# A change to a kernel

A Trainium2 kernel in raw Bass for eight cores. Each change is traced through the code before it is run; then its result is given, and at the end why.

## The inputs

From the reference program:

~~~python
D_MODEL = 2048
BATCH = 16
SEQ = 256
DEPTH = 1
DEC_BATCH = 4
DEC_SEQ = 2048
PAST_LEN = 512
GRID_W = 64
N_HEADS_A = 16
HEAD_DIM_A = 64
WIDTH_A = N_HEADS_A * HEAD_DIM_A
NA_ROWS = 8
NA_COLS = 16
N_GROUPS_B = 8
GROUP_DIM_B = 128
WIDTH_B = N_GROUPS_B * GROUP_DIM_B
CHUNK = 128
MIX_WIDTH = WIDTH_A + WIDTH_B
IN_WIDTH = 3 * WIDTH_A + 2 * WIDTH_B
D_FF = 5632
N_MOD = 9
EPS = 1e-6
Q_BLOCK = 128
NEG_INF = -1e30
def setup_inputs(seed: int = 0) -> dict:
    key = jax.random.key(seed)
    ks = jax.random.split(key, 26)
    f32 = jnp.float32
    D, L = D_MODEL, DEPTH
    def nrm(k, shape, s):
        return jax.random.normal(k, shape, f32) * s
    def gain(k, shape):
        return 1.0 + 0.01 * jax.random.normal(k, shape, f32)
    return {
        "x_prompt": nrm(ks[0], (BATCH, SEQ, D), 1.0),
        "x_sample": nrm(ks[1], (DEC_BATCH, DEC_SEQ, D), 1.0),
        "cache_k": nrm(ks[2], (DEC_BATCH, L, PAST_LEN, N_HEADS_A, HEAD_DIM_A), 1.0),
        "cache_v": nrm(ks[3], (DEC_BATCH, L, PAST_LEN, N_HEADS_A, HEAD_DIM_A), 1.0),
        "c": nrm(ks[4], (DEC_BATCH, D), 1.0),
        "c_ctx": nrm(ks[5], (D,), 1.0),
        "w_ada": nrm(ks[6], (L, D, N_MOD * D), 0.1 * D ** -0.5),
        "b_ada": nrm(ks[7], (L, N_MOD * D), 0.01),
        "ffn1_norm": gain(ks[8], (L, D)),
        "ffn1_w_gate": nrm(ks[9], (L, D, D_FF), D ** -0.5),
        "ffn1_w_up": nrm(ks[10], (L, D, D_FF), D ** -0.5),
        "ffn1_w_down": nrm(ks[11], (L, D_FF, D), D_FF ** -0.5),
        "mix_norm": gain(ks[12], (L, D)),
        "w_in": nrm(ks[13], (L, D, IN_WIDTH), D ** -0.5),
        "rpb": nrm(ks[14], (L, N_HEADS_A, 2 * NA_ROWS - 1, 2 * NA_COLS - 1), 0.1),
        "gmlp_norm": gain(ks[15], (L, WIDTH_B)),
        "w_s": nrm(ks[16], (L, N_GROUPS_B, CHUNK, CHUNK), CHUNK ** -0.5),
        "b_s": gain(ks[17], (L, N_GROUPS_B, CHUNK)),
        "out_norm_a": gain(ks[18], (L, WIDTH_A)),
        "out_norm_b": gain(ks[19], (L, WIDTH_B)),
        "w_out": nrm(ks[20], (L, MIX_WIDTH, D), MIX_WIDTH ** -0.5),
        "ffn2_norm": gain(ks[21], (L, D)),
        "ffn2_w_gate": nrm(ks[22], (L, D, D_FF), D ** -0.5),
        "ffn2_w_up": nrm(ks[23], (L, D, D_FF), D ** -0.5),
        "ffn2_w_down": nrm(ks[24], (L, D_FF, D), D_FF ** -0.5),
        "final_norm": gain(ks[25], (D,)),
    }
~~~

## The kernel

This version passes the check below. Parts that the changes do not touch are left out, as marked.

~~~python
import contextlib
import numpy as np
import concourse.bass as bass
import concourse.mybir as mybir
from concourse.bass_utils import run_bass_kernel_spmd
F32 = mybir.dt.float32
BF16 = mybir.dt.bfloat16
AF = mybir.ActivationFunctionType
ALU = mybir.AluOpType
AX = mybir.AxisListType
D = 2048
DFF = 5632
NFG = 22
# ... lines 14 to 37 left out
    def up(self, key):
        self.value += self.step
        self.at[key] = self.value
        return self.sem, self.step
# ... lines 42 to 57 left out
    def wait_ge(self, sig, key):
        value = 1 if self.first else sig.at[key]
        if self.first or self.met.get(sig, 0) < value:
            self.met[sig] = value
            self.h.wait_ge(sig.sem, value)
class Group:
    pass
def weave(main, *sides):
    state = [[gen, start, start, every, 0] for gen, start, every in sides]
    m = 0
    for _ in main:
        for s in state:
            while s[0] is not None and s[1] <= m:
                if next(s[0], "end") == "end":
                    s[0] = None
                s[4] += 1
                s[1] = s[2] + s[4] * s[3]
        m += 1
    for s in state:
        if s[0] is not None:
            for _ in s[0]:
                pass
# ... lines 80 to 82 left out
def ffn_order(nunits, lead):
    done = 0
# ... lines 85 to 133 left out
def mixin_plan(g):
# ... lines 135 to 140 left out
    def add(kind, **kw):
# ... lines 142 to 173 left out
        ev.bank = g.turn_bank % 8
# ... lines 175 to 179 left out
        elif kind in ("u", "vg"):
            free[ev.bank] = [("mx_ev_act", (ev.i, "cp"))]
        elif kind == "gs":
            free[ev.bank] = [("n_rstd", ("ms", 1, g.tiles_own.index(ev.tile)))]
# ... lines 184 to 253 left out
class Builder:
# ... lines 255 to 296 left out
    def f32(self, kb, n):
        off = int(kb * 256)
        assert off * 4 == kb * 1024 and off + n <= WORDS, (kb, n)
        return self.arena[:, off:off + n]
# ... lines 301 to 304 left out
    def bank(self, b, n=512):
        return self.ps[:, b * 512:b * 512 + n]
# ... lines 307 to 312 left out
    def site(self, name, sq, rstd, ntmp, Dn):
        z = Group()
# ... lines 315 to 320 stand in the diff
        self.ident = f32(0, 128)
        self.onesb = b16(0.5, 128)
        self.modT = f32(0.75, 288).rearrange("p (s m) -> p s m", s=2)
        self.coef = f32(1.875, 160).rearrange("p (s k c) -> p s k c", s=2, k=5)
        self.gains_t = f32(2.5, 64).rearrange("p (k c) -> p k c", k=4)
# ... lines 326 to 331 stand in the diff
        self.sq4 = [b16(H0 + 32 + 4 * k, 2048).rearrange("p (r t) -> p r t", r=4) for k in range(2)]
        self.xSH = f32(X0, 16 * 1280).rearrange("p (c t) -> p c t", c=16)
# ... lines 334 to 347 left out
        self.psq = b16(T0 + 8, 512).rearrange("p (c t) -> p c t", c=4)
        self.n2 = self.site("n2", [b16(T0 + k, 512) for k in range(4)],
# ... lines 350 to 355 stand in the diff
        g = self.GS = Group()
        g.name, g.isS, g.nsub_all, g.nts = "S", True, 10, 8
        g.tiles_all, g.tiles_own = self.sh, self.sh[:2]
        g.hsub = lambda dc, ts: hS[ts // 4][:, dc, (ts % 4) * 128:(ts % 4 + 1) * 128]
        g.n = self.n2
# ... lines 361 to 382 left out
        self.p1 = self.site("p1", None, [self.rstdP], [f32(72, 512), f32(82, 512)], D)
        self.p1.sets = (0, 0)
# ... lines 385 to 389 left out
        self.F1P.fin, self.F1P.fin_banks, self.F1P.sites = self.p2, (6,), ("p1",)
# ... lines 391 to 432 left out
        self.s2 = [self.tile("s%d" % k, 1, 512, lambda dc, k=k: self.xS2[:, dc, 512 * k:512 * k + 512],
                             lambda dc, k=k: h2[k][:, dc, :], 512 * k) for k in range(2)]
# ... lines 435 to 440 stand in the diff
        self.tp2 = self.tile("p", 0, 512, lambda dc: xP2[dc // 8][:, dc % 8, :], lambda dc: hP2[:, dc, :])
# ... lines 442 to 447 stand in the diff
        self.rstd4 = [f32(T0 + 10 + 0.125 * k, 4) for k in range(3)]
        self.fgain = f32(4, 2048)
        self.ostage = [f32(kb, 2048) for kb in [12, 20, 28] * 3 + [G0, G0 + 8, G0 + 16]]
    def ffn(self, name, which, tiles, gkb, akb, weights, gk, mode, lead):
        F = Group()
        F.name, F.which, F.tiles, F.weights, F.gk, F.mode, F.lead = name, which, tiles, weights, gk, mode, lead
        F.units = [(fg, t) for fg in range(NFG) for t in range(len(tiles))]
        F.wg = [self.b16(gkb + 4 * k, 2048).rearrange("p (c f) -> p c f", c=16) for k in range(3)]
        F.wu = [self.b16(gkb + 12 + 4 * k, 2048).rearrange("p (c f) -> p c f", c=16) for k in range(3)]
        F.wd = [self.b16(WD0 + 8 * k, 4096).rearrange("p (fc d) -> p fc d", fc=2) for k in range(2)]
        F.sg = self.f32(akb, 512)
        F.actb = [self.b16(akb + 2 + 2 * k, 1024).rearrange("p (fc t) -> p fc t", fc=2) for k in range(3)]
        F.fin = None
# ... lines 461 to 464 left out
            self.arena = es.enter_context(nc.sbuf_tensor("arena", [128, WORDS], F32))
# ... lines 466 to 486 left out
    def sp_program(self, e):
        S = self.S
# ... lines 489 to 499 left out
        for k in range(2):
            e.wait_ge(S("n_tmp"), ("n2", "s%d" % k, 15))
            e.h.dma_start(out=self.xscr[:, :, 512 * k:512 * k + 512], in_=self.xSH[:, :, 512 * k:512 * k + 512]).then_inc(
                *S("xs_out%d" % k, True).up("all"))
        e.wait_ge(S("n_tmp"), ("n2", "s2", 15))
# ... lines 505 to 509 left out
        e.wait_ge(S("n_h"), ("n2", "s2", 15))
# ... lines 511 to 517 left out
        e.wait_ge(S("mx_mm"), ("S", g.plan[-1].i))
        for k in range(4):
            e.h.dma_start(out=self.xP1[:, 4 * k:4 * k + 4, :], in_=self.xpscr[:, 4 * k:4 * k + 4, :]).then_inc(*S("xp_in%d" % k, True).up("p1"))
# ... lines 521 to 532 left out
        for ev in g.stores:
            e.wait_ge(S("mx_ev_" + ev.st), ("P", ev.i, "st"))
# ... lines 535 to 540 left out
        e.wait_ge(S("gm_out"), ("P", 3, 1, 0))
        e.wait_ge(S("mx_mm"), ("P", g.plan[-1].i))
# ... lines 543 to 548 left out
        e.wait_ge(S("fu_mm"), ("f2", len(self.F2.units) - 3, 1))
# ... lines 550 to 560 left out
    def sp_ph(self, e, k):
        S = self.S
        if k < 2:
            e.wait_ge(S("gv_vn"), ("S", 3))
        else:
            e.wait_ge(S("n_tmp"), ("p1", "p", 2 * k - 3))
        e.h.dma_start(out=self.phst[k % 2], in_=self.xpscr[:, 2 * k:2 * k + 2, :]).then_inc(*S("ph_in%d" % (k % 2), True).up(k))
    def sp_xs(self, e, k):
        S = self.S
        e.h.dma_start(out=self.xS2[:, 2 * k:2 * k + 2, :], in_=self.xscr[:, 2 * k:2 * k + 2, :]).then_inc(*S("xs_in%d" % k, True).up("all"))
    def sp_eb(self, e, k):
        S = self.S
# ... lines 573 to 576 left out
    def sp_prompt_in(self, e):
        S = self.S
        e.wait_ge(S("n_h"), ("n1", "s2", 15))
        for k in range(9):
# ... lines 581 to 585 left out
            if k:
                ts, half = divmod(k - 1, 2)
                e.wait_ge(S("pp_ev_act"), k - 1)
                e.wait_ge(S("pp_ev_dve"), k - 1)
                e.h.dma_start(out=self.xpscr[:, half * 8:half * 8 + 8, ts * 128:(ts + 1) * 128], in_=self.pout).then_inc(*S("pp_out", True).up(k - 1))
        e.wait_ge(S("pp_out", True), 7)
    def pool_program(self, e):
        S = self.S
        F = self.F1S
# ... lines 595 to 610 left out
        for si in range(5, 20):
            self.pool_slab(e, g, si)
            if si == 5:
                e.wait_ge(S("xs_out0", True), "all")
                e.wait_ge(S("xs_out1", True), "all")
                e.wait_ge(S("n_tmp"), ("n2", "s2", 15))
                e.h.dma_start(out=g.wsT, in_=self.w_sT_s.rearrange("p (g i) -> p g i", g=8)).then_inc(*S("ws_S", True).up("all"))
        vlast = [ev.i for ev in g.plan if ev.kind == "v"][-1]
        F = self.F1P
        done = self.slab_done(g)
        e.wait_ge(S("mx_mm"), ("S", vlast))
        e.h.dma_start(out=self.cvb, in_=self.cv.rearrange("(s p) c -> p s c", p=128)).then_inc(*S("cv_in", True).up("all"))
        for which, k, slab in ((0, 0, 15), (0, 1, 15), (0, 2, 16), (1, 0, 16), (1, 1, 17), (1, 2, 17)):
            self.pool_gu(e, F, which, k, ("S", done[slab]))
        self.pool_wd(e, F, 0, ("S", done[18]))
        self.pool_wd(e, F, 1, ("S", done[19]))
        weave(self.pool_ffn(e, F, self.GP), (self.pool_prefetch(e), 312, 14))
        g = self.GP
        e.wait_ge(S("sa_pv"), NS - 1)
        e.h.dma_start(out=g.wsT, in_=self.w_sT.rearrange("p (g i) -> p g i", g=8)).then_inc(*S("ws_P", True).up("all"))
        for si in range(5, 20):
# ... lines 632 to 656 stand in the diff
    def pool_out(self, e, t):
        S = self.S
        e.wait_ge(S("fg_in", True), "all")
        for st in range(4):
            o = self.ostage[4 * t + st]
            for q in range(4):
                if YSIDE[16 * t + 4 * st + q] == "act":
# ... lines 664 to 669 stand in the diff
        done = {ev.si: ev.i for ev in g.plan if ev.last_of_slab and ev.si is not None}
        if g.isS:
            kb = [ev.i for ev in g.plan if ev.kind == "kb"][-1]
            done.update({si: kb for si in range(4)})
        else:
            done.update({0: 0, 1: 0})
        return done
    def pool_slab(self, e, g, si):
        S = self.S
        if si >= 5:
            e.wait_ge(S("mx_mm"), (g.name, self.slab_done(g)[si - 5]))
# ... lines 681 to 684 left out
    def pool_wo(self, e, j):
        S = self.S
        slot = self.wo_slot(j)
        e.h.dma_start(out=self.wo[slot], in_=self.w_out[j % 8].rearrange("p (c f) -> p c f", c=16)).then_inc(
            *S("sl_in%d" % slot, True).up(("o", j)))
    def pool_prefetch(self, e):
        S = self.S
# ... lines 692 to 697 left out
        S = self.S
# ... lines 699 to 712 left out
        S = self.S
# ... lines 714 to 720 left out
    def pool_gu(self, e, F, up, hc, after):
        S = self.S
        if after is not None:
            e.wait_ge(S("mx_mm"), after)
        dst = (F.wu if up else F.wg)[hc % 3]
        e.h.dma_start(out=dst, in_=F.weights[up][hc].rearrange("p (c f) -> p c f", c=16)).then_inc(
            *S("%s_w%s%d" % (F.name, "gu"[up], hc % 3), True).up(hc))
    def pool_wd(self, e, F, fg, after):
        S = self.S
        if after is not None:
            e.wait_ge(S("mx_mm"), after)
        e.h.dma_start(out=F.wd[fg % 2], in_=F.weights[2][fg].rearrange("p (fc d) -> p fc d", fc=2)).then_inc(
            *S("%s_wd%d" % (F.name, fg % 2), True).up(fg))
    def pool_ffn(self, e, F, nxt):
        S, f = self.S, F.name
        nt = len(F.tiles)
        for what, u, i in ffn_order(len(F.units), F.lead):
            if what == "mark":
# ... lines 739 to 744 stand in the diff
                e.wait_ge(S("fd_mm"), (f, u, 15))
                if fg + 2 < NFG:
                    self.pool_wd(e, F, fg + 2, None)
                elif nxt is not None:
                    self.pool_slab(e, nxt, fg + 2 - NFG + 3)
            elif what == "gu" and i % 16 == 15:
                for fc, up in ([(0, 0), (0, 1), (1, 0), (1, 1)] if u == 0 else [(i // 32, i // 16 % 2)]):
                    if u == 0 and i < 63:
                        continue
                    hc = 2 * fg + fc
                    if hc + 3 < 2 * NFG:
                        e.wait_ge(S("fu_mm" if up else "fg_mm"), (f, u, fc))
                        self.pool_gu(e, F, up, hc + 3, None)
    def pe_program(self, e):
        S = self.S
# ... lines 760 to 774 left out
        e.wait_ge(S("fd_acc"), ("f1s", len(self.F1S.units) - 1, 15))
        for t in range(3):
            e.wait_ge(S("n_rstd"), ("n2", "s%d" % t))
# ... lines 778 to 780 left out
        weave(self.pe_ffn(e, self.F1P), (self.pe_attn_s(e), 0, 1.75))
        e.wait_ge(S("fd_acc"), ("f1p", len(self.F1P.units) - 1, 15))
        e.wait_ge(S("n_rstd"), ("p2", "p"))
        e.wait_ge(S("n_rstd"), ("ms", 0, 0))
        e.wait_ge(S("n_rstd"), ("ms", 0, 1))
        self.pe_mixin(e, self.GP)
        self.pe_mixin_end(e, self.GP)
        weave(self.pe_mixout(e, "S", self.s2, self.ms, 0, self.s3, (2, 3)), (self.pe_attn_p(e), 0, 2.5))
        run(self.pe_mixout(e, "P", [self.tp2], self.mp, 8, self.p3, (5,)))
        e.wait_ge(S("mo_acc"), ("P", 15, 0))
# ... lines 791 to 797 stand in the diff
            for k in range(a, b):
                self.pe_ada(e, k)
            yield
    def pe_x_in(self, e, ts):
        S = self.S
        e.wait_ge(S("x_in%d" % (ts % 3), True), ts)
        for q in range(4):
            k = 4 * ts + q
            if XPREV[k] is not None:
# ... lines 807 to 811 left out
    def pe_norm1(self, e, t, groups):
        S = self.S
        e.wait_ge(S("c_ones"), "all")
        n = self.sh[t].n
        if t:
            e.wait_ge(S("n_rstd"), ("n1", "s%d" % (t - 1)))
        for gr in groups:
            e.wait_ge(S("n_sq"), ("n1", t, gr))
# ... lines 820 to 822 left out
            mm.then_inc(*S("n_sum").up(("n1", t, gr)))
    def pe_ada(self, e, a):
        S = self.S
# ... lines 826 to 828 left out
        if a in (8, 16, 24, 28, 32, 48):
            e.wait_ge(S("mod_ev"), (16 + {8: 0, 16: 4, 24: 8, 28: 12, 32: 14, 48: 16}[a], 1))
        j = ADA[a]
        for dc in range(16):
# ... lines 833 to 843 left out
    def pe_prompt_in(self, e):
        S = self.S
        for k in range(9):
# ... lines 847 to 851 left out
            if k:
                e.wait_ge(S("pp_ev_act"), k - 1)
                e.wait_ge(S("pp_ev_dve"), k - 1)
# ... lines 855 to 864 left out
    def pe_prompt_sum(self, e, k, part):
        S = self.S
        ts, half = divmod(k, 2)
        if k == 0 and part == 0:
            e.wait_ge(S("n_rstd"), ("n1", "s2"))
# ... lines 870 to 874 left out
    def pe_stat(self, e, z, t, dc, n, bank, first, stop):
        S = self.S
        k = z.at_pe
        z.at_pe += 1
# ... lines 879 to 884 stand in the diff
        z.at_pe += 1
        e.wait_ge(S("n_sq"), (z.name, t, dc))
        for st in range(4):
            mm = e.h.matmul(self.bank(4 + t % 2)[:, 4 * t + st:4 * t + st + 1], lhsT=z.sq[k % 4][:, st * 128:(st + 1) * 128],
                            rhs=self.onesb[:, 0:1], start=dc == 0 and st == 0, stop=dc == 15 and st == 3, skip_group_check=True)
        mm.then_inc(*S("n_sum").up((z.name, t, dc)))
    def pe_ffn(self, e, F):
        S, f = self.S, F.name
        units = F.units
        downs, late = [], []
        for what, u, i in ffn_order(len(units), F.lead):
# ... lines 896 to 898 left out
            fg, t = units[u]
            T = F.tiles[t]
            n = T.n
            if what == "gu":
# ... lines 903 to 924 left out
                continue
            k = len(downs)
            if i == 0:
                e.wait_ge(S("%s_wd%d" % (f, fg % 2), True), fg)
# ... lines 929 to 931 left out
            for fc in range(2):
                mm = e.h.matmul(self.bank(2 + k % 2, n), lhsT=F.wd[fg % 2][:, fc, i * 128:(i + 1) * 128],
                                rhs=F.actb[u % len(F.actb)][:, fc, 0:n], start=fc == 0, stop=fc == 1)
# ... lines 935 to 940 stand in the diff
        for t, i in late:
            self.pe_ffn_stat(e, F, t, i)
    def pe_ffn_stat(self, e, F, t, dc):
        S = self.S
        T = F.tiles[t]
        if F is self.F2:
# ... lines 947 to 959 stand in the diff
            if ev.kind == "kb":
                T = ev.tile
                for dc in range(16):
                    e.wait_ge(S("n_h"), (g.n.name, T.name, dc))
                    for b in range(8):
                        si = b // 2
                        if dc == 0:
                            e.wait_ge(S("sl_in%d" % si, True), (nm, si))
                            for name, key in ev.prevs[b] or []:
                                e.wait_ge(S(name), (nm,) + key)
                        mm = e.h.matmul(self.bank(b, T.n), lhsT=g.slots[si][:, dc, (b % 2) * 128:(b % 2 + 1) * 128], rhs=T.h(dc),
                                        start=dc == 0, stop=dc == 15)
                mm.then_inc(*S("mx_mm").up((nm, ev.i)))
# ... lines 973 to 975 left out
            if ev.kind == "kc":
# ... lines 977 to 982 left out
                mm.then_inc(*S("mx_mm").up((nm, ev.i)))
                continue
            for name, key in ev.prev or []:
                e.wait_ge(S(name), key if name in ("gm_add", "n_rstd") else (nm,) + key)
            if ev.kind == "gs":
                t = g.tiles_own.index(ev.tile)
                for k in range(8):
                    e.wait_ge(S("n_sq"), ("ms", 1, t, k))
                    mm = e.h.matmul(self.bank(ev.bank), lhsT=self.onesb, rhs=self.gsq[k], start=k == 0, stop=k == 7)
                mm.then_inc(*S("n_sum").up(("ms", 1, t)))
                continue
            if ev.kind == "kx":
# ... lines 995 to 998 left out
                mm.then_inc(*S("mx_mm").up((nm, ev.i)))
                continue
            if ev.kind == "ck":
# ... lines 1002 to 1005 left out
                mm.then_inc(*S("mx_mm").up((nm, ev.i)))
# ... lines 1007 to 1025 left out
            mm.then_inc(*S("mx_mm").up((nm, ev.i)))
    def pe_mixin_end(self, e, g):
        S, nm = self.S, g.name
# ... lines 1029 to 1031 left out
        S, g = self.S, self.GS
# ... lines 1033 to 1062 left out
    def pe_half_norm(self, e, z, banks):
        S = self.S
        prior = None
        for gi in range(len(z.groups) + 1):
            for k in range(8):
                if prior is not None:
                    pg, pk = prior
                    sq = z.at_pe
                    z.at_pe += 1
                    e.wait_ge(S("n_sq"), (z.name,) + z.groups[pg] + (pk,))
                    e.h.matmul(self.bank(banks[pg]), lhsT=self.onesb, rhs=z.sq[sq % 4], start=pk == 0, stop=pk == 7).then_inc(
# ... lines 1074 to 1077 left out
        S, g = self.S, self.GP
# ... lines 1079 to 1104 left out
            yield
        yield from self.pe_half_norm(e, self.mp, (4, 5))
# ... lines 1107 to 1113 stand in the diff
            j = j0 + d // 2
            e.wait_ge(S("sl_in%d" % self.wo_slot(j), True), ("o", j))
            for t, T in enumerate(tiles):
                if cnt >= 2:
                    e.wait_ge(S("mo_acc"), keys[cnt - 2])
                for mc in range(16):
# ... lines 1120 to 1124 left out
                    if mc == 15:
                        mm.then_inc(*S("mo_mm").up((nm, d, t)))
                        keys.append((nm, d, t))
# ... lines 1128 to 1140 stand in the diff
        e.wait_ge(S("fd_acc"), ("f2", len(self.F2.units) - 3 + t, 15))
        for st in range(4):
            for q in range(4):
                k = 16 * t + 4 * st + q
                if YPREV[k] is not None:
                    pt, pr = divmod(YPREV[k], 16)
                    e.wait_ge(S("y_ev_" + YSIDE[YPREV[k]]), (pt,) + divmod(pr, 4))
                if YBANKS[k] == 4:
                    e.wait_ge(S("n_rstd"), ("fin", 2))
                for r in range(4):
                    mm = e.h.transpose(self.bank(YBANKS[k])[:, r * 128:(r + 1) * 128], T.x(4 * q + r)[:, st * 128:(st + 1) * 128], self.ident)
                mm.then_inc(*S("y_mm").up((t, st, q)))
                yield
    def act_program(self, e):
        S = self.S
# ... lines 1156 to 1158 left out
        s0, s1, s2 = self.sh
# ... lines 1160 to 1173 left out
        for a, b in MOD1:
            run(self.act_apply(e, self.n1, self.sh, range(a, b)))
        weave(self.act_ffn(e, self.F1S), (self.act_prompt_in(e), 160, 30))
        self.act_mixin(e, self.GS)
        weave(self.act_ffn(e, self.F1P), (self.act_attn_s(e), 0, 1.75))
        self.act_mixin(e, self.GP)
        weave(self.act_mixout(e, "S", self.s2, self.s3), (self.act_attn_p(e), 0, 2.5))
        weave(self.act_mixout(e, "P", [self.tp2], self.p3), (self.act_apply(e, self.s3, self.s2), 0, 1.9))
        N = len(self.F2.units)
        weave(self.act_ffn(e, self.F2), (self.act_apply(e, self.p3, [self.tp2]), 0, 1.5),
              (self.act_out(e, 0), 16 * (N - 1) + 6, 0.6), (self.act_out(e, 1), 16 * N + 6, 0.7))
        run(self.act_out(e, 2))
    def act_x_in(self, e, a, b):
        S = self.S
# ... lines 1188 to 1192 left out
    def act_norm1(self, e, t, ts, groups):
        S = self.S
# ... lines 1195 to 1197 left out
        for gr in groups:
            if gr >= 2:
                e.wait_ge(S("n_sum"), ("n1", t, gr - 2))
            elif t:
                e.wait_ge(S("n_sum"), ("n1", t - 1, gr + 2))
            e.h.activation(self.sq4[gr % 2][:, :, 0:n], self.xSH[:, 4 * gr:4 * gr + 4, 512 * t:512 * t + n], AF.Square).then_inc(
                *S("n_sq").up(("n1", t, gr)))
    def act_rstd1(self, e, t):
        n = self.sh[t].n
        e.wait_ge(self.S("n_sum"), ("n1", t, 3))
        self.act_rstd(e, self.n1.rstd[t][:, 0:n], self.bank(7, n), D, ("n1", "s%d" % t))
    def act_rstd(self, e, out, sums, Dn, key):
        S = self.S
        e.h.activation(out, sums, AF.Ln, scale=1.0 / Dn, bias=self.eps_t).then_inc(*S("n_ln").up(key))
        e.wait_ge(S("n_ln"), key)
        e.h.activation(out, out, AF.Exp, scale=-0.5).then_inc(*S("n_rstd").up(key))
    def act_apply(self, e, z, tiles, chunks=range(16)):
        S = self.S
        for T in tiles:
            if z is self.p1:
                e.wait_ge(S("gm_out"), ("S", 3, 1, 1))
            for dc in chunks:
                e.wait_ge(S("n_tmp"), (z.name, T.name, dc))
                e.h.activation(T.h(dc), z.ntmp[dc % 2][:, 0:T.n], AF.Identity, bias=self.mod(T.s, z.sets[1])[:, dc:dc + 1]).then_inc(
                    *S("n_h").up((z.name, T.name, dc)))
# ... lines 1223 to 1233 stand in the diff
            e.wait_ge(S("pp_tr"), k)
            if k:
                e.wait_ge(S("pp_out", True), k - 1)
            e.h.copy(self.pout[:, 0:4, :], self.bank(5).rearrange("p (r t) -> p r t", r=4)).then_inc(*S("pp_ev_act").up(k))
            yield
            for part in range(2):
                if part:
                    e.wait_ge(S("pp_sum"), (k, 0))
                elif k:
                    e.wait_ge(S("pp_sum"), (k - 1, 1))
                e.wait_ge(S("pp_ev_dve" if part else "pp_ev_act"), k)
                e.h.activation(self.psq, self.pout[:, 4 * part:4 * part + 4, :], AF.Square).then_inc(*S("pp_sq").up((k, part)))
# ... lines 1246 to 1248 left out
    def act_ffn(self, e, F):
        S, f = self.S, F.name
        units = F.units
        prior = None
        for what, u, i in ffn_order(len(units), F.lead):
            if what == "mark":
                yield
                continue
            fg, t = units[u]
            T = F.tiles[t]
            if what == "gu":
                if (u == 0 and i == 63) or (u > 0 and i % 32 == 15):
                    for fc in (range(2) if u == 0 else [i // 32]):
                        e.wait_ge(S("fg_mm"), (f, u, fc))
                        if prior is not None:
                            e.wait_ge(S("f_act"), prior)
                        e.h.activation(F.sg[:, 0:T.n], self.bank(2 * fc if u == 0 else 0, T.n), AF.Silu if F.mode == "silu" else AF.Tanh,
                                       scale=1.0 if F.mode == "silu" else 0.5).then_inc(*S("f_silu").up((f, u, fc)))
# ... lines 1267 to 1273 stand in the diff
                    e.wait_ge(S("sa_mix"), NS - 1)
                if F is self.F1S and t == 0 and i == 0:
                    e.wait_ge(S("pp_out", True), 7)
                self.act_square(e, F.fin, (F.fin.name, T.name if F is not self.F2 else t, i), T.x(i), T.n)
        if F.fin is not None:
            self.act_ffn_rstd(e, F, len(F.tiles) - 1)
    def act_ffn_rstd(self, e, F, t):
        S = self.S
        T, z = F.tiles[t], F.fin
        if F is self.F2:
            e.wait_ge(S("n_sum"), ("fin", t, 15))
            self.act_rstd(e, self.rstd4[t], self.bank(4 + t % 2)[:, 4 * t:4 * t + 4], D, ("fin", t))
            return
        e.wait_ge(S("n_sum"), (z.name, T.name, 15))
# ... lines 1288 to 1297 left out
    def act_mixin(self, e, g):
        S, nm = self.S, g.name
        tiles = list(g.tiles_all)
# ... lines 1301 to 1303 left out
        for ev in g.plan:
            if ev.kind == "kc":
                e.wait_ge(S("mx_mm"), (nm, ev.i))
# ... lines 1307 to 1310 left out
            if ev.kind == "kb":
                e.wait_ge(S("mx_mm"), (nm, ev.i))
# ... lines 1313 to 1320 left out
            if ev.kind == "u":
                e.wait_ge(S("mx_mm"), (nm, ev.i))
                e.h.activation(g.gu[:, 2 * (ev.si - 4) + ev.cc, ev.tile.tok:ev.tile.tok + ev.tile.n], self.bank(ev.bank, ev.tile.n),
                               AF.Gelu_apprx_tanh).then_inc(*S("mx_ev_act").up((nm, ev.i, "cp")))
            elif ev.kind == "vg":
                s, ts = ev.si - 8, ev.ts
                n = s * g.nts + ts
                e.wait_ge(S("mx_mm"), (nm, ev.i))
# ... lines 1329 to 1334 left out
                e.h.activation(g.gsq[n % 2], g.gv[s % 2][:, ts, :], AF.Square).then_inc(*S("gv_sq").up((nm, s, ts)))
# ... lines 1336 to 1340 left out
            elif ev.kind == "gsq":
                t = g.tiles_own.index(ev.tile)
                if t:
                    e.wait_ge(S("n_sum"), ("ms", 1, t - 1))
                for k in range(8):
                    e.wait_ge(S("gm_out"), (nm, k // 2, k % 2, t))
                    e.h.activation(self.gsq[k], g.gu[:, k, t * 512:t * 512 + 512], AF.Square).then_inc(*S("n_sq").up(("ms", 1, t, k)))
            elif ev.kind == "gs":
                t = g.tiles_own.index(ev.tile)
                e.wait_ge(S("n_sum"), ("ms", 1, t))
# ... lines 1351 to 1354 left out
            elif ev.kind in ("q", "v", "ck", "kx") and ev.side == "act":
                e.wait_ge(S("mx_mm"), (nm, ev.i))
                dst, src = self.mix_dst(g, ev)
                e.h.copy(dst, src).then_inc(*S("mx_ev_act").up((nm, ev.i, "cp")))
# ... lines 1359 to 1365 left out
            if ev.st == "act":
                e.wait_ge(S("mx_mm"), (nm, ev.i))
# ... lines 1368 to 1372 left out
        S = self.S
# ... lines 1374 to 1385 left out
        S = self.S
# ... lines 1387 to 1410 left out
    def act_half_norm(self, e, z):
        for gi in range(len(z.groups) + 1):
            for k in range(8):
                if gi and k == 2:
                    key = (z.name,) + z.groups[gi - 1]
                    e.wait_ge(self.S("n_sum"), key + (7,))
# ... lines 1417 to 1422 left out
        S = self.S
# ... lines 1424 to 1443 left out
    def act_mixout(self, e, nm, tiles, z):
        S = self.S
        for d in range(16):
            for t, T in enumerate(tiles):
                for _ in range(3):
                    yield
                e.wait_ge(S("mo_acc"), (nm, d, t))
                self.act_square(e, z, (z.name, T.name, d), T.x(d), T.n)
                yield
        for t, T in enumerate(tiles):
            e.wait_ge(S("n_sum"), (z.name, T.name, 15))
            self.act_rstd(e, z.rstd[t], self.bank((2 + t) if nm == "S" else 5, T.n), D, (z.name, T.name))
    def act_out(self, e, t):
        S = self.S
# ... lines 1458 to 1466 left out
    def out_place(self, e, t, st):
        S = self.S
        k = 4 * t + st
        e.wait_ge(S("n_rstd"), ("fin", t))
        e.wait_ge(S("fu_mm"), ("f2", len(self.F2.units) - 2, 1))
        if 3 <= k < 9:
            e.wait_ge(S("y_out%d" % (k % 3), True), k - 3)
        if k >= 9:
            e.wait_ge(S("fu_mm"), ("f2", len(self.F2.units) - 1, 1))
    def dve_program(self, e):
        S = self.S
        e.h.memset(self.eps_t, EPS).then_inc(*S("c_eps").up("all"))
        e.h.memset(self.onesb, 1.0).then_inc(*S("c_ones").up("all"))
        s0, s1, s2 = self.sh
# ... lines 1481 to 1484 left out
        run(self.dve_apply(e, self.n1, self.sh, range(*MOD1[0])))
        for k in range(1, 5):
            self.dve_mod1(e, k)
            run(self.dve_apply(e, self.n1, self.sh, range(*MOD1[k])))
        weave(self.dve_ffn(e, self.F1S), (self.dve_ada_side(e), 24, 7),
              (self.dve_ada_rest(e), 150, 8.25), (self.dve_prompt_in(e), 160, 30))
        self.dve_mixin(e, self.GS)
        weave(self.dve_ffn(e, self.F1P), (self.dve_attn_s(e), 0, 1.75))
        self.dve_mixin(e, self.GP)
        weave(self.dve_mixout(e, "S", self.s2), (self.dve_attn_p(e), 0, 2.5))
        weave(self.dve_mixout(e, "P", [self.tp2]), (self.dve_apply(e, self.s3, self.s2), 0, 1.9))
        N = len(self.F2.units)
        weave(self.dve_ffn(e, self.F2), (self.dve_apply(e, self.p3, [self.tp2]), 0, 1.5),
              (self.dve_out(e, 0), 16 * (N - 1) + 6, 0.6), (self.dve_out(e, 1), 16 * N + 6, 0.7))
        run(self.dve_out(e, 2))
    def dve_x_in(self, e, a, b):
        S = self.S
# ... lines 1502 to 1506 left out
    def dve_mod1(self, e, k):
        S = self.S
# ... lines 1509 to 1511 left out
        for s in range(2):
            e.wait_ge(S("mod_ev"), (16 + a, s))
            e.h.scalar_tensor_tensor(self.coef[:, s, 0, a:b], self.mod(s, 1)[:, a:b], 1.0, self.gains_t[:, 0, a:b], ALU.add, ALU.mult).then_inc(
                *S("coef").up(("n1", k, s)))
        e.wait_ge(S("coef"), ("n1", k, 1))
    def dve_ada(self, e, j0, j1, after):
        S = self.S
        e.wait_ge(S("ada_mm"), after)
        psv = self.bank(4)[:, 0:288].rearrange("p (j s) -> p j s", s=2)
        for s in range(2):
            e.h.tensor_tensor(self.modT[:, s, j0:j1], psv[:, j0:j1, s], self.bada_t[:, j0:j1], ALU.add).then_inc(*S("mod_ev").up((j0, s)))
    def dve_ada_side(self, e):
        S = self.S
# ... lines 1525 to 1527 left out
        for s in range(2):
            e.wait_ge(S("mod_ev"), (32, s))
# ... lines 1530 to 1532 left out
    def dve_ada_rest(self, e):
        S = self.S
# ... lines 1535 to 1537 left out
        for s in range(2):
            e.wait_ge(S("mod_ev"), (48, s))
            for kk, mi, gi in ((2, 4, 1), (3, 7, 2)):
# ... lines 1541 to 1546 stand in the diff
        for T in tiles:
            ti = int(T.name[1:] or 0) if T.name != "p" else 0
            e.wait_ge(S("n_rstd"), (z.name, T.name))
            for dc in chunks:
                if z is self.p1 and dc % 2 == 0:
                    e.wait_ge(S("ph_in%d" % (dc // 2 % 2), True), dc // 2)
                if z.count >= 2:
                    e.wait_ge(S("n_h"), z.tmps[z.count - 2])
                z.tmps.append((z.name, T.name, dc))
                z.count += 1
                e.h.scalar_tensor_tensor(z.ntmp[dc % 2][:, 0:T.n], T.x(dc), self.coef[:, T.s, z.sets[0], dc:dc + 1], z.rstd[ti][:, 0:T.n],
                                         ALU.mult, ALU.mult).then_inc(*S("n_tmp").up((z.name, T.name, dc)))
                yield
    def dve_prompt_in(self, e):
        S = self.S
        for k in range(8):
# ... lines 1563 to 1566 left out
            e.h.tensor_copy(self.pout[:, 4:8, :], self.bank(6).rearrange("p (r t) -> p r t", r=4)).then_inc(*S("pp_ev_dve").up(k))
# ... lines 1568 to 1570 left out
    def dve_ffn(self, e, F):
        S, f = self.S, F.name
# ... lines 1573 to 1575 left out
        for what, u, i in ffn_order(len(units), F.lead):
# ... lines 1577 to 1579 left out
            fg, t = units[u]
# ... lines 1581 to 1606 left out
            elif F is self.F1P:
                e.wait_ge(S("xp_in%d" % (i // 4), True), "p1")
            e.h.scalar_tensor_tensor(T.x(i), self.bank(2 + nd % 2, n), self.coef[:, T.s, F.gk, i:i + 1], T.x(i), ALU.mult, ALU.add).then_inc(
                *S("fd_acc").up((f, u, i)))
            nd += 1
    def dve_gate(self, e, F, u, fc):
        S = self.S
        n = F.tiles[F.units[u][1]].n
        e.wait_ge(S("f_silu"), (F.name, u, fc))
        e.h.scalar_tensor_tensor(F.sg[:, 0:n], F.sg[:, 0:n], 1.0, self.bank(2 * fc if u == 0 else 0, n), ALU.add, ALU.mult).then_inc(
            *S("f_s1").up((F.name, u, fc)))
    def dve_mixin(self, e, g):
        S, nm = self.S, g.name
        tiles = list(g.tiles_all)
# ... lines 1621 to 1625 left out
        for ev in g.plan:
            if ev.kind == "kc":
                e.wait_ge(S("mx_mm"), (nm, ev.i))
# ... lines 1629 to 1631 left out
            elif ev.kind == "kb":
                e.wait_ge(S("mx_mm"), (nm, ev.i))
# ... lines 1634 to 1641 left out
            elif ev.kind == "vg":
# ... lines 1643 to 1645 left out
                if s >= 2 and ts == 0:
                    e.wait_ge(S("n_rstd"), ("gv", nm, s - 2))
                e.h.tensor_reduce(g.gss[s % 2][:, 2 * ts:2 * ts + 2], g.gsq[n % 2].rearrange("p (g c) -> p g c", g=2), AX.X, ALU.add).then_inc(
# ... lines 1649 to 1651 left out
            elif ev.kind == "gm":
# ... lines 1653 to 1657 left out
                key = (nm, s, ev.gg, ev.half)
                e.h.tensor_tensor(g.gtmp[k].rearrange("p (s i) -> p s i", s=4), self.bank(ev.bank).rearrange("p (s i) -> p s i", s=4),
                                  g.bs[:, gr * 128:(gr + 1) * 128].unsqueeze(1).broadcast_to([128, 4, 128]), ALU.add).then_inc(
                    *S("gm_add").up(key))
                e.wait_ge(S("gm_add"), key)
                c0 = 512 * ev.half
                e.h.tensor_tensor(g.gu[:, gr, c0:c0 + 512], g.gtmp[k], g.gu[:, gr, c0:c0 + 512], ALU.mult).then_inc(*S("gm_out").up(key))
            elif ev.kind in ("q", "v", "ck", "kx") and ev.side == "dve":
                e.wait_ge(S("mx_mm"), (nm, ev.i))
                dst, src = self.mix_dst(g, ev)
                e.h.tensor_copy(dst, src).then_inc(*S("mx_ev_dve").up((nm, ev.i, "cp")))
# ... lines 1669 to 1677 left out
            if ev.st == "dve":
                e.wait_ge(S("mx_mm"), (nm, ev.i))
# ... lines 1680 to 1683 left out
    def dve_vn(self, e, g, s):
        S, nm = self.S, g.name
        e.wait_ge(S("n_rstd"), ("gv", nm, s))
# ... lines 1687 to 1696 left out
        S, g = self.S, self.GS
# ... lines 1698 to 1731 left out
    def dve_half(self, e, z, half, t, k, part, rstd):
        S = self.S
        e.wait_ge(S("n_rstd"), (z.name, half, t))
        part = part[:, k, t * 512:t * 512 + 512]
        e.h.scalar_tensor_tensor(part, part, self.gmix_t[:, 8 * half + k:8 * half + k + 1], rstd, ALU.mult, ALU.mult).then_inc(
            *S("n_hm").up((z.name, half, t, k)))
    def dve_attn_p(self, e):
        S, g = self.S, self.GP
# ... lines 1740 to 1748 left out
    def dve_mixout(self, e, nm, tiles):
        S = self.S
        cnt = 0
        for d in range(16):
            for t, T in enumerate(tiles):
                for _ in range(3):
                    yield
                e.wait_ge(S("mo_mm"), (nm, d, t))
                if nm == "S":
                    e.wait_ge(S("xs_in%d" % (d // 2), True), "all")
                else:
                    e.wait_ge(S("xp_in%d" % (d // 4), True), "p2")
                e.h.scalar_tensor_tensor(T.x(d), self.bank(cnt % 2, T.n), self.mod(T.s, 5)[:, d:d + 1], T.x(d), ALU.mult, ALU.add).then_inc(
                    *S("mo_acc").up((nm, d, t)))
                cnt += 1
                yield
    def dve_out(self, e, t):
        S = self.S
# ... lines 1767 to 1791 left out
    T = np.full((16, 2, 64, 20, 64), NEG, np.float32)
# ... lines 1793 to 1831 left out
    for core in range(N_CORES):
# ... lines 1833 to 1865 left out
    for core in range(N_CORES):
# ... lines 1867 to 1878 left out
~~~

## The check

Each version is built for the chip and then run in the instruction-level simulator with its race detector on. The run must end, and the outputs must be finite and agree with the reference within bounds. A version can fail by a data race, a semaphore race, a deadlock, NaN or inf, wrong values, a read of memory that it has not written, or a refusal by the build. The simulator fills memory that was never written with NaN and refuses most reads of bytes that still belong to an earlier tile.

## Change 1, to the kernel above

~~~diff
--- before.py
+++ after.py
@@ -315,6 +315,7 @@
         z.name, z.sq, z.rstd, z.ntmp, z.Dn = name, sq, rstd, ntmp, Dn
         z.at_pe = z.count = 0
         z.squares, z.tmps = [], []
+        z.pooled, z.adds = (), 0
         return z
     def layout(self):
         f32, b16 = self.f32, self.b16
@@ -326,6 +327,7 @@
         self.gmix_t = f32(2.75, 16)
         self.bada_t = f32(2.8125, 144)
         self.cvec_t = f32(3.375, 32)
+        self.ones32 = f32(2.8125, 128)
         self.scT = b16(3.5, 32)
         self.eps_t = f32(3.5625, 1)
         self.stage = [f32(kb, 2048) for kb in (WD0, WD0 + 8, G1 + 12)]
@@ -350,6 +352,7 @@
                             [f32(T0 + 4, 512), f32(T0 + 6, 512), f32(T0 + 8, 256)],
                             [f32(A0, 512), f32(A0 + 2, 512)], D)
         self.n2.sets = (2, 3)
+        self.n2.pooled = ("s0", "s1")
         self.F1S = self.ffn("f1s", 1, self.sh, G0, A0, (self.w1g, self.w1u, self.w1d), 1, "silu", 9)
         self.F1S.actb += [b16(G1 + 12 + 2 * k, 1024).rearrange("p (fc t) -> p fc t", fc=2) for k in range(6)]
         self.F1S.fin, self.F1S.fin_banks, self.F1S.sites = self.n2, (5, 6, 7), ("n1", "n1", "n1")
@@ -435,6 +438,7 @@
         self.s3 = self.site("s3", [b16(T0 + k, 512) for k in range(4)], [f32(T0 + 4, 512), f32(T0 + 6, 512)],
                             [f32(116, 512), f32(118, 512)], D)
         self.s3.sets = (3, 6)
+        self.s3.pooled = ("s0", "s1")
         xP2 = [f32(100, 4096).rearrange("p (c t) -> p c t", c=8), f32(164, 4096).rearrange("p (c t) -> p c t", c=8)]
         self.xP2 = xP2
         hP2 = b16(180, 8192).rearrange("p (c t) -> p c t", c=16)
@@ -442,6 +446,7 @@
         self.p3 = self.site("p3", [b16(T0 + k, 512) for k in range(4)], [f32(T0 + 8, 512)],
                             [f32(T0 + 4, 512), f32(T0 + 6, 512)], D)
         self.p3.sets = (3, 6)
+        self.p3.pooled = ("p",)
         self.F2 = self.ffn("f2", 2, self.s2 + [self.tp2], G0, 116, (self.w2g, self.w2u, self.w2d), 4, "silu", 1)
         self.fin = self.site("fin", [b16(T0 + k, 512) for k in range(4)], None, None, D)
         self.F2.fin, self.F2.fin_banks, self.F2.sites = self.fin, (4, 4, 4), ("s3", "s3", "p3")
@@ -632,25 +637,31 @@
             self.pool_slab(e, g, si)
         done = self.slab_done(g)
         F = self.F2
-        for j in range(15):
-            if j < 5:
-                e.wait_ge(S("mx_mm"), ("P", done[15 + j]))
-            else:
-                e.wait_ge(S("mo_mm"), self.mo_key(j - 5))
+        for j in range(5):
+            e.wait_ge(S("mx_mm"), ("P", done[15 + j]))
             self.pool_wo(e, j)
-        e.wait_ge(S("mo_mm"), self.mo_key(10))
-        self.pool_gu(e, F, 0, 0, None)
-        self.pool_gu(e, F, 0, 1, None)
-        e.wait_ge(S("mo_mm"), self.mo_key(11))
-        self.pool_gu(e, F, 1, 0, None)
-        e.wait_ge(S("mo_mm"), self.mo_key(13))
-        self.pool_wo(e, 15)
-        self.pool_gu(e, F, 1, 1, None)
-        self.pool_gu(e, F, 0, 2, None)
-        self.pool_gu(e, F, 1, 2, None)
-        e.wait_ge(S("mo_mm"), self.mo_key(15))
-        self.pool_wd(e, F, 0, None)
-        self.pool_wd(e, F, 1, None)
+        for nm, tiles, z in (("S", self.s2, self.s3), ("P", [self.tp2], self.p3)):
+            for d in range(16):
+                if d % 2:
+                    k = d // 2 if nm == "S" else 8 + d // 2
+                    e.wait_ge(S("mo_mm"), self.mo_key(k))
+                    if k < 10:
+                        self.pool_wo(e, k + 5)
+                    elif k == 10:
+                        self.pool_gu(e, F, 0, 0, None)
+                        self.pool_gu(e, F, 0, 1, None)
+                    elif k == 11:
+                        self.pool_gu(e, F, 1, 0, None)
+                    elif k == 13:
+                        self.pool_wo(e, 15)
+                        self.pool_gu(e, F, 1, 1, None)
+                        self.pool_gu(e, F, 0, 2, None)
+                        self.pool_gu(e, F, 1, 2, None)
+                    elif k == 15:
+                        self.pool_wd(e, F, 0, None)
+                        self.pool_wd(e, F, 1, None)
+                for T in tiles:
+                    self.pool_add(e, z, T.name, d, T.n)
         run(self.pool_ffn(e, F, None))
         for t in range(3):
             self.pool_out(e, t)
@@ -664,6 +675,17 @@
                     e.wait_ge(S("y_ev_act"), (t, st, q))
                     i = e.h.tensor_tensor(o[:, q * 512:(q + 1) * 512], o[:, q * 512:(q + 1) * 512], self.fgain[:, q * 512:(q + 1) * 512], ALU.mult)
             i.then_inc(*S("y_gain").up((t, st)))
+    def pool_add(self, e, z, name, dc, n):
+        S = self.S
+        if dc == 0:
+            return
+        k = z.adds % 4
+        z.adds += 1
+        e.wait_ge(S("n_sq"), (z.name, name, dc))
+        if dc > 1:
+            e.wait_ge(S("sq_add"), (z.name, name, dc - 1))
+        acc = z.rstd[self.tile_no(name)][:, 0:n]
+        e.h.tensor_tensor(acc, acc, z.sq[k][:, 0:n], ALU.add).then_inc(*S("sq_add").up((z.name, name, dc)))
     def mo_key(self, j):
         return ("S", 2 * j + 1, 1) if j < 8 else ("P", 2 * (j - 8) + 1, 0)
     def slab_done(self, g):
@@ -739,6 +761,8 @@
                 yield
                 continue
             fg, t = F.units[u]
+            if what == "dn" and fg == NFG - 1 and F is self.F1S and t < 2:
+                self.pool_add(e, F.fin, "s%d" % t, i, F.tiles[t].n)
             if t != nt - 1:
                 continue
             if what == "dn" and i == 15 and (fg + 2 < NFG or nxt is not None):
@@ -791,7 +815,7 @@
         for t in ("s0", "s1"):
             e.wait_ge(S("n_rstd"), ("s3", t))
         N = len(self.F2.units)
-        weave(self.pe_ffn(e, self.F2), (self.pe_out(e, 0), 16 * (N - 1) + 6, 0.6), (self.pe_out(e, 1), 16 * N + 6, 0.7))
+        weave(self.pe_ffn(e, self.F2), (self.pe_p3(e), 2, 1), (self.pe_out(e, 0), 16 * (N - 1) + 6, 0.6), (self.pe_out(e, 1), 16 * N + 6, 0.7))
         run(self.pe_out(e, 2))
     def pe_ada_early(self, e):
         for a, b in ((16, 24), (24, 28), (28, 32)):
@@ -879,6 +903,15 @@
         e.wait_ge(S("n_sq"), (z.name, t, dc))
         e.h.matmul(self.bank(bank, n), lhsT=self.onesb, rhs=z.sq[k % 4][:, 0:n], start=first, stop=stop).then_inc(
             *S("n_sum").up((z.name, t, dc)))
+    def pe_p3(self, e):
+        self.pe_pooled(e, self.p3, "p", 512, 5)
+        yield
+    def pe_pooled(self, e, z, name, n, bank):
+        S = self.S
+        e.wait_ge(S("c_ones32"), "all")
+        e.wait_ge(S("sq_add"), (z.name, name, 15))
+        e.h.matmul(self.bank(bank, n), lhsT=self.ones32, rhs=z.rstd[self.tile_no(name)][:, 0:n], start=True, stop=True).then_inc(
+            *S("n_sum").up((z.name, name, 15)))
     def pe_stat_out(self, e, z, t, dc):
         S = self.S
         k = z.at_pe
@@ -935,6 +968,10 @@
             downs.append((f, u, i))
             mm.then_inc(*S("fd_mm").up((f, u, i)))
             if F.fin is not None and fg == NFG - 1:
+                if F is self.F1S and t and i == (2 if t == 1 else 11):
+                    self.pe_ffn_pooled(e, F, t - 1)
+                if F is self.F1S and t < 2:
+                    continue
                 late.append((t, i))
                 if len(late) > 2:
                     self.pe_ffn_stat(e, F, *late.pop(0))
@@ -947,13 +984,13 @@
             self.pe_stat_out(e, F.fin, t, dc)
             return
         if F is self.F1S and dc == 0:
-            if t < 2:
-                e.wait_ge(S("pp_ev_act" if t == 0 else "pp_ev_dve"), 7)
-            else:
-                e.wait_ge(S("n_rstd"), ("p1", "p"))
+            e.wait_ge(S("n_rstd"), ("p1", "p"))
         if F is self.F1P and dc == 0:
             e.wait_ge(S("sa_cp"), NS - 1)
         self.pe_stat(e, F.fin, T.name, dc, T.n, F.fin_banks[t], dc == 0, dc == 15)
+    def pe_ffn_pooled(self, e, F, t):
+        e.wait_ge(self.S("pp_ev_act" if t == 0 else "pp_ev_dve"), 7)
+        self.pe_pooled(e, F.fin, F.tiles[t].name, F.tiles[t].n, F.fin_banks[t])
     def pe_mixin(self, e, g):
         S, nm = self.S, g.name
         for ev in g.plan:
@@ -1107,7 +1144,7 @@
     def pe_mixout(self, e, nm, tiles, zin, j0, z, banks):
         S = self.S
         cnt = 0
-        keys, late = [], []
+        keys = []
         if nm == "P":
             e.wait_ge(S("mo_acc"), ("S", 15, 1))
         for d in range(16):
@@ -1128,13 +1165,10 @@
                     if mc % 4 == 3 and mc < 15:
                         yield
                 cnt += 1
-                late.append((T, t, d))
-                if len(late) > 1:
-                    T1, t1, d1 = late.pop(0)
-                    self.pe_stat(e, z, T1.name, d1, T1.n, banks[t1], d1 == 0, d1 == 15)
+                if nm == "P" and d == 2:
+                    for k in range(2):
+                        self.pe_pooled(e, self.s3, "s%d" % k, 512, 2 + k)
                 yield
-        for T1, t1, d1 in late:
-            self.pe_stat(e, z, T1.name, d1, T1.n, banks[t1], d1 == 0, d1 == 15)
     def pe_out(self, e, t):
         S = self.S
         T = self.F2.tiles[t]
@@ -1223,11 +1257,17 @@
                 yield
     def act_square(self, e, z, key, src, n):
         S = self.S
+        if key[1] in z.pooled and key[2] == 0:
+            e.h.activation(z.rstd[self.tile_no(key[1])][:, 0:n], src, AF.Square).then_inc(*S("n_sq").up(key))
+            return
         k = len(z.squares)
         if k >= 4:
-            e.wait_ge(S("n_sum"), z.squares[k - 4])
+            before = z.squares[k - 4]
+            e.wait_ge(S("sq_add" if before[1] in z.pooled else "n_sum"), before)
         z.squares.append(key)
         e.h.activation(z.sq[k % 4][:, 0:n], src, AF.Square).then_inc(*S("n_sq").up(key))
+    def tile_no(self, name):
+        return 0 if name == "p" else int(name[1:])
     def act_prompt_in(self, e):
         S = self.S
         for k in range(8):
@@ -1267,7 +1307,7 @@
                         prior = (f, u, fc)
                 continue
             if F.fin is not None and fg == NFG - 1:
-                if t and i == 5:
+                if t and i == (14 if F is self.F1S and t == 2 else 5):
                     self.act_ffn_rstd(e, F, t - 1)
                 e.wait_ge(S("fd_acc"), (f, u, i))
                 if F is self.F1P and i == 0:
@@ -1541,6 +1581,8 @@
                 e.h.scalar_tensor_tensor(self.coef[:, s, kk, :], self.mod(s, mi), 1.0, self.gains_t[:, gi, :], ALU.add, ALU.mult)
             e.h.tensor_scalar(self.coef[:, s, 4, :], self.mod(s, 8), 0.5, None, ALU.mult).then_inc(*S("coef").up("rest" if s else "rest0"))
         e.wait_ge(S("coef"), "rest")
+        e.wait_ge(S("mod_ev"), (48, 1))
+        e.h.memset(self.ones32, 1.0).then_inc(*S("c_ones32").up("all"))
         yield
     def dve_apply(self, e, z, tiles, chunks=range(16)):
         S = self.S
~~~

### Trace

1. Hunks in order.
 - `site` gains `pooled`, `adds`.
 - `ones32` is 128 fp32 at 2.8125 KiB, over `bada_t`.
 - `n2.pooled = ("s0", "s1")`, `s3.pooled = ("s0", "s1")`, `p3.pooled = ("p",)`.
 - The Pool program interleaves weight loads with `pool_add`.
 - `pool_add` and its semaphore `sq_add` are new; `pool_ffn` calls it for F1S, t < 2.
 - PE gets `pe_p3`, `pe_pooled` (fp32 matmul of `ones32` with the accumulator) and `pe_ffn_pooled`.
 - `pe_ffn` skips `pe_stat` for F1S t < 2.
 - `pe_mixout` drops all stats and puts the s3 sums at P, d == 2, banks 2 and 3.
 - `act_square` sends dc 0 of a pooled tile to `z.rstd`. The F1S t = 2 rstd call moves from i = 5 to 14.
 - `dve_ada_rest` memsets `ones32`.

2. Is `ones32` safe over `bada_t`? `bada_t` is 144 fp32 from 2880 B to 3456 B; `ones32` ends at 3392 B, before `cvec_t`. The DVE reads `bada_t` in `dve_ada`. The memset comes after `e.wait_ge(S("mod_ev"), (48, 1))`; `mod_ev` counts upward on one engine, so that wait covers the earlier reads. PE waits for `c_ones32`. This holds on the printed lines.

3. `pool_add` operands: an fp32 accumulator and a bf16 square, both SBUF, on GpSimd. No PSUM operand, so the engine restriction is respected. Each add waits for `n_sq` of its dc and for the previous `sq_add`. The `n_sq` of dc 1 follows dc 0 on ACT's counter, so the seed is covered. Whether `n2.rstd[0]`, at T0+4, still serves an earlier user cannot be seen fully; the `pp_out` 7 wait precedes the square at t = 0, i = 0.

4. Slot indices for n2, pooled tiles. ACT uses `k = len(z.squares)`, and dc 0 is not appended. s0 dc 1 gets k = 0 (slot 0), dc 8 gets k = 7 (slot 3), dc 15 gets k = 14 (slot 2). s1 dc 1 gets k = 15, dc 15 gets k = 29 (slot 1). Pool's `z.adds` runs 0 to 29 in the same order. Reuse waits on `sq_add` of k - 4. The two sides agree.

5. Does s2, which is not pooled, agree too? ACT appends s2 dc 0 at k = 30, slot 2; dc 1 in slot 3; dc 2 at k = 32, slot 0; dc 15 at k = 45, slot 1. PE reads in `pe_stat` with `k = z.at_pe` and `rhs=z.sq[k % 4]`. `z.at_pe` is raised only in the stat paths. For F1S t < 2 the new `continue` stands before `late.append((t, i))`, so s0 and s1 no longer raise it; `pe_pooled` does not raise it either. PE therefore reads s2 dc 0 from slot 0, dc 1 from slot 1, dc 2 from slot 2. The offset is 30 mod 4 = 2. Before the change both sides had counted 32.

6. What does that do to order? `late` holds more than two entries only after down i = 2 of t = 2, so PE issues dc 0's stat after that matmul. It waits for `n_sq` (n2, s2, 0) and reads slot 0. ACT's square of s2 dc 2 writes slot 0. Its waits are `fd_acc` (f1s, 65, 2) and, with `before = squares[28] = ("n2","s1",14)`, `sq_add`. `fd_acc` 2 needs only PE's down matmul 2, issued before the stat, plus the DVE. Neither wait names PE's read.

7. Middle trip, s2 dc 6: PE reads slot 2. ACT's dc 8 (k = 38) writes slot 2 after `n_sum` of dc 4 only, not dc 6. Again unordered. Last trip: PE's dc 15 reads slot 3, which holds dc 13's square. The sum takes s1's dc 14 and 15 instead of s2's own last two if timing is kind. So this is a read and a write of the same bytes with nothing between, and wrong statistics besides. The engines run independently, as the Trainium skill's architecture page says, and only a semaphore would order them.

8. Deadlock around F1S pooling? PE at t = 1, i = 2 waits `sq_add` (s0, 15), which needs ACT's, DVE's and Pool's work on unit 63, already fed. ACT's rstd(0) comes at t = 1, i = 5, after PE's issue. rstd(1) at i = 14 follows PE's i = 11. ACT's s2 squares need `n_sum` of dc - 4, issued by lag. No cycle.

9. The s3 sums: do they come in time? DVE runs `weave(self.dve_mixout(e, "P", ...), (self.dve_apply(e, self.s3, self.s2), 0, 1.9))`. Main first yields before any wait; at m = 0 the side starts and issues `e.wait_ge(S("n_rstd"), ("s3", "s0"))`, ahead of the accumulation (P, 0, 0). ACT supplies that rstd after `n_sum` (s3, s0, 15). PE issues that sum only at the end of P's d == 2. But at d = 2, `cnt` is 2, so PE first waits `mo_acc` for `keys[0]` = (P, 0, 0), which DVE issues after its blocked wait. PE waits for DVE, DVE for ACT, ACT for PE. That cycle is certain; it lies much later, in the P mixout.

10. Remaining: s3 and p3 have only pooled tiles, so `at_pe` does not matter there. `pe_p3` starts at mark 2 of F2 and `pool_add` for p runs before Pool's F2 work. Bank use in 2 and 3 against attention P is in lines left out.

11. Weighing. Two faults are certain on the printed lines. The n2 slot mismatch is met first, in the last block of FFN 1: PE reads `sq[0]` for s2 dc 0 while ACT may write it for dc 2. The P-mixout cycle follows later, and a detector reporting only after the run would show the hang instead. The forecast is a failure by data race, with the hang as the next candidate.

Verdict before the run: it fails with a data race (chance of passing: 2 in 100).

### Result

The version failed with a data race.

~~~text
RaceCondition: Single-core race (core 0)
WRITE(arena) without proper synchronization with prior op READ(arena) which is PE instruction #8952, but this WRITE is only synchronized with PE instructions through #8951.
Prior Instruction I-10686 :  PE Matmult out=[dt.float32@ps_set+3584:[[4096, 128], [1, 256]]] in=[dt.bfloat16@arena_set+100352:[[106400, 128], [1, 256]], dt.bfloat16@arena_set+256:[[106400, 128], [1, 128]]] start_tensor_calc=True stop_tensor_calc=False tile_size=(128, 128) tile_position=(0, 0)  update:S[n_sum]++1
Current Instruction I-28651 : ACT Activation out=[dt.bfloat16@arena_set+100352:[[106400, 128], [1, 256]]] in=[dt.float32@arena_set+4608:[[53200, 128], [1, 256]], 0, 1, 0] func=ActivationFunctionType.Square  update:S[n_sq]++1
~~~

## Trying a fix

Steps 5 and 6 found it: PE matmul #8952 (bank 7, offset 3584, `start_tensor_calc=True`) is the s2 dc 0 sum reading slot 0 at 100352, and ACT's Square I-28651 rewrites that slot, ordered only through #8951. `at_pe` must count the 30 pooled squares before s2's first stat. Step 9's P-mixout cycle is mended too.

~~~diff
--- before.py
+++ after.py
@@ -972,4 +972,6 @@
                     self.pe_ffn_pooled(e, F, t - 1)
                 if F is self.F1S and t < 2:
+                    if i:
+                        F.fin.at_pe += 1
                     continue
                 late.append((t, i))
@@ -1166,8 +1168,8 @@
                         yield
                 cnt += 1
-                if nm == "P" and d == 2:
-                    for k in range(2):
-                        self.pe_pooled(e, self.s3, "s%d" % k, 512, 2 + k)
                 yield
+        if nm == "S":
+            for t, T in enumerate(tiles):
+                self.pe_pooled(e, z, T.name, T.n, banks[t])
     def pe_out(self, e, t):
         S = self.S
~~~

With `at_pe` at 30, PE reads s2 dc 0 from slot 2, where ACT wrote it, and ACT's `n_sum` wait guards its reuse. The s3 sums now stand at the end of the S mixout, where the old last stats stood, so they precede every P wait. Remaining risks are the early seeds in `s3.rstd` and `p3.rstd`, whose bytes may serve left-out sites during attention P, and `pe_p3` at mark 2, which rests on the left-out `ffn_order`. Chance of passing: 77 in 100.

The patched version passed the check.

The pass confirms that slot numbers and reader agree; it proves neither hunk alone, and the P-mixout cycle was never run into. The patched version was not run on a chip. The patch cures the fault and keeps the pooling. It gives up the late place of the s3 sums: TensorE now waits for Pool's last s3 adds before it leaves the S mixout. `at_pe` could instead be set to 30 once, before s2's first stat.

## Why change 1 failed

The deciding rule comes from the code: the wait on `squares[k - 4]` protects a slot only if the reader numbers the slots as the writer does. Before the change `pe_stat` read every tile and both sides stood at 32 when s2 began.

A chip would be harmed: engines synchronise only through semaphores, and even with kind timing the sum is wrong.

The second fault, found in the trace and not run, has its own rule: a sum that another engine's queue waits for must be issued before TensorE waits for work behind that wait.

The trace in hindsight. The forecast was right, by the right cause. Steps 5 and 6 decided it, and the message confirms the pair for chunk 0. The slots, indices and bytes of steps 2, 4, 5 and 7 recount correctly.

One clause of step 10 is too broad: Pool's first F2 weight loads, from `k == 10` on, come between the adds for p, and only `pool_ffn` follows them all. Nothing turned on it. Step 3 is likewise too broad in saying that each add waits for the previous `sq_add`: `if dc > 1` leaves the add of dc 1 without that wait. It needs only the seed and its own square, which its `n_sq` wait covers.

Step 9's cycle follows from printed lines, but was not run: the simulator stopped first. The patched version does not have it, since TensorE issues the s3 sums at the end of the S mixout, before any `mo_acc` wait on a P key. Step 11's alternative of a detector that reports only after the run is settled: the race was reported. Step 3 on earlier users of `n2.rstd[0]` and step 10 on banks 2 and 3 rested on left-out lines; the passing run reported nothing there.

To carry over. When some tiles of a shared ring move to another reader, recount every engine's ring index at the first tile that stays: producer and remaining consumer must name the same slot, or the reuse wait guards the wrong read.
